# A change to a kernel

A Trainium2 kernel in Tile. Each change is traced through the code before it is run; then its result is given, and at the end why.

## The inputs

From the reference program:

~~~python
D_MODEL = 1024
BATCH = 1
SEQ = 512
DEPTH = 2
N_MIXERS = 2
SB_HEADS = 16
SB_HEAD_DIM = D_MODEL // SB_HEADS
Q_BLOCK = 128
D_RNN = (D_MODEL * 5) // 4
LRU_BLOCKS = 10
LRU_BLOCK_W = D_RNN // LRU_BLOCKS
CONV_W = 4
LRU_C = 8.0
D_FF = ((8 * D_MODEL // 3 + 127) // 128) * 128
N_SUB = 3
MACARON_W = 0.5
EPS = 1e-6
N_SB_LAYERS = (DEPTH + 1) // 2
N_LRU_LAYERS = DEPTH // 2
HEAD_DIM = 64
ROPE_THETA = 10000.0
RMS_EPS = 1e-6
N_BRANCH = 3
A_HEADS = 6
A_WIDTH = A_HEADS * HEAD_DIM
A_BLOCK = 256
A_TOPK = 3
A_QCHUNK = 32
B_HEADS = 6
B_WIDTH = B_HEADS * HEAD_DIM
B_KV_DIM = HEAD_DIM
B_TOPK = 256
B_IDX_HEADS = 4
B_IDX_DIM = HEAD_DIM
B_QCHUNK = 128
C_GROUPS = ((128, 1), (512, 4), (2048, 16))
C_SLOTS = 4
C_HEADS = C_SLOTS * len(C_GROUPS)
C_WIDTH = C_SLOTS * HEAD_DIM
C_BLOCK = 128
IN_WIDTH = sum(IN_SPLITS)
IN_OFFSETS = tuple(int(o) for o in np.cumsum(IN_SPLITS)[:-1])
_drawn_inputs = setup_inputs
def setup_inputs(seed=0):
    out = dict(first_inputs(seed))
    for name, value in second_inputs(seed + 1).items():
        if name != "x":
            out[name + "_2"] = value
    return out
def setup_inputs(seed=0):
    import zlib
    import numpy as np
    out = dict(_drawn_inputs(seed))
    spreads = {}
    factors = {'lru_b_r': 5.628, 'norm_g_2': 5.272, 'final_norm_g_2': 2.808}
    for name, (base, spread) in spreads.items():
        noise = np.random.default_rng([zlib.crc32(name.encode()), seed]).standard_normal(out[name].shape)
        drawn = base * np.exp(spread * noise) if base else spread * noise
        out[name] = jnp.asarray(drawn.astype(out[name].dtype))
    for name, factor in factors.items():
        out[name] = (out[name] * factor).astype(out[name].dtype)
    return out
~~~

## The kernel

This version passes the check below. Parts that the changes do not touch are left out, as marked.

~~~python
import contextlib
import heapq
import numpy as np
import concourse.bass as bass
from concourse import mybir
import concourse._compat as _compat
def _warn_once_fixed(msg, *args, **kwargs):
    pass
_compat.warn_once_per_call_stack = _warn_once_fixed
_compat.log.warn_once_per_call_stack = _warn_once_fixed
try:
    bass.log.warn_once_per_call_stack = _warn_once_fixed
except Exception:
    pass
F32 = mybir.dt.float32
F32R = mybir.dt.float32r
I32 = mybir.dt.int32
AF = mybir.ActivationFunctionType
OP = mybir.AluOpType
S = 512
D = 1024
KD = 8
DFF = 2816
KF = 22
DR = 1280
KR = 10
HD = 64
NEG = -1.0e30
FILL = -3.0e38
PICK = -3.3e38
O_AQ, O_AK, O_AV, O_AG = 0, 384, 768, 1152
O_BQ, O_BK, O_BV, O_BG = 1536, 1920, 1984, 2048
O_IQ, O_IK, O_IW = 2432, 2688, 2752
O_CQ, O_CK, O_CV, O_CG, O_MG = 2756, 3524, 4292, 5060, 5316
ROPE = np.concatenate([np.r_[16 * q:16 * q + 16, 32 + 16 * q:48 + 16 * q] for q in range(2)])
def span(a, n=128):
    return np.arange(a, a + n)
def ropecols(*starts):
    return np.concatenate([s + ROPE for s in starts])
def _each(br, *names):
    return [f"{n}{br}{m}" for m in range(KD) for n in names]
HYBRID_ORDER = (
    "idx vab aqk0 aqk1 ag0 aqk2 ag1 ag2 cv0 cqk00 cqk01 cg0 cg1 cv1 mg00 br00 mg01 br01 cqk10 mg02 br02 mg03 br03 "
    "cqk11 mg04 br04 bq0 mg05 br05 cqk20 mg06 br06 bq1 cqk21 mg07 br07 bq2 bg0 bg1 bg2").split()
HYBRID_ORDER += _each(2, "mg") + _each(2, "br") + _each(1, "mg") + _each(1, "br") + [f"out{m}" for m in range(KD)]
PAIRS = "A0 A1 A2 C00 C01 C10 C11 B0 C20 C21 B1 B2".split()
def segments():
    segs = []
    def ffn(l, i, mods):
        gu = [("ffn_w_gu", (l, i), span(128 * f + (DFF if u else 0))) for f in range(KF) for u in (0, 1)]
        jobs = [("gu0", gu[:3], KD)]
        jobs += [(f"gu{j}", [gu[j]], KD) for j in range(3, 2 * KF)]
        jobs += [(f"dn{m}", [("ffn_w_down", (l, i), span(128 * m))], KF) for m in range(KD)]
        segs.append((f"ffn{l}{i}", jobs, mods))
    def mod(l, s, j, a, b):
        return ((l, s, j), a, b)
    ffn(0, 0, [mod(0, 0, 2, 0.0, 0.15), mod(0, 1, 1, 0.15, 0.3), mod(0, 1, 0, 0.3, 0.45), mod(0, 1, 2, 0.45, 0.6),
               mod(0, 2, 1, 0.68, 0.78), mod(0, 2, 0, 0.78, 0.88), mod(0, 2, 2, 0.88, 0.98)])
    def q(p):
        return ("sb_w_qkv", (0,), span(128 * p))
    def k(p):
        return ("sb_w_qkv", (0,), span(D + 128 * p))
    jobs = []
    jobs.append(("v0", [("sb_w_qkv", (0,), span(2 * D, 512))], KD))
    for p in range(8):
        jobs.append((f"qk{p}", [q(p), k(p)], KD))
        if p == 2:
            jobs.append(("v1", [("sb_w_qkv", (0,), span(2 * D + 512, 512))], KD))
    for part in range(2):
        jobs += [(f"wo{part}{m}", [("sb_w_o", (0,), span(128 * m))], range(4 * part, 4 * part + 4)) for m in range(KD)]
    segs.append(("sb", jobs, []))
    ffn(0, 1, [mod(1, 0, 1, 0.05, 0.35), mod(1, 0, 0, 0.35, 0.65), mod(1, 0, 2, 0.65, 0.95)])
    ffn(1, 0, [mod(1, 1, 1, 0.02, 0.2), mod(1, 1, 0, 0.2, 0.4), mod(1, 1, 2, 0.4, 0.6),
               mod(1, 2, 1, 0.68, 0.78), mod(1, 2, 0, 0.78, 0.88), mod(1, 2, 2, 0.88, 0.98)])
    def xb(n):
        return ("lru_w_in", (0,), span(DR + 128 * n))
    jobs = [("xb0", [xb(n) for n in range(4)], KD)]
    order = ["xb4", "ri0", "ri1", "xb5", "ri2", "xb6", "ri3", "ri4", "xb7", "ri5", "xb8", "ri6", "ri7", "xb9", "ri8",
             "ga0", "ri9", "ga1"] + [f"ga{n}" for n in range(2, KR)]
    for o in order:
        n = int(o[2:])
        if o[:2] == "xb":
            jobs.append((o, [xb(n)], KD))
        elif o[:2] == "ga":
            jobs.append((o, [("lru_w_in", (0,), span(128 * n))], KD))
        else:
            jobs.append((o, [("lru_w_r", (0, n), span(0)), ("lru_w_i", (0, n), span(0))], 1))
    wo = [("lru_w_out", (0,), span(128 * m)) for m in range(KD)]
    jobs.append(("wo0", wo[:4], KR))
    jobs += [(f"wo{m}", [wo[m]], KR) for m in range(4, KD)]
    segs.append(("lru", jobs, []))
    ffn(1, 1, [])
    for l in range(2):
        def w(cols):
            return ("w_in_2", (l,), cols)
        jobs = []
        ab = np.concatenate([span(O_AV, 384), span(O_BV, 64), span(O_IW, 4), np.full(60, -1)])
        jobs.append(("idx", [w(ropecols(O_BK, O_IK)), w(ropecols(O_IQ, O_IQ + 64)), w(ropecols(O_IQ + 128, O_IQ + 192))], KD))
        jobs.append(("vab", [w(ab)], KD))
        todo = {}
        for p in range(3):
            todo[f"aqk{p}"] = [w(ropecols(O_AQ + 128 * p, O_AQ + 128 * p + 64)), w(ropecols(O_AK + 128 * p, O_AK + 128 * p + 64))], KD
            todo[f"bq{p}"] = [w(ropecols(O_BQ + 128 * p, O_BQ + 128 * p + 64))], KD
            todo[f"ag{p}"] = [w(span(O_AG + 128 * p))], KD
            todo[f"bg{p}"] = [w(span(O_BG + 128 * p))], KD
            for q in range(2):
                o = 256 * p + 128 * q
                todo[f"cqk{p}{q}"] = [w(ropecols(O_CQ + o, O_CQ + o + 64)), w(ropecols(O_CK + o, O_CK + o + 64))], KD
        for q in range(2):
            todo[f"cv{q}"] = [w(span(O_CV + 256 * q, 256 + 256 * q))], KD
            todo[f"cg{q}"] = [w(span(O_CG + 128 * q))], KD
        for br, (name, kt) in enumerate((("w_br_a_2", 3), ("w_br_b_2", 3), ("w_br_c_2", 2))):
            for m in range(KD):
                todo[f"mg{br}{m}"] = [w(span(O_MG + D * br + 128 * m))], KD
                todo[f"br{br}{m}"] = [(name, (l,), span(128 * m))], kt
        for m in range(KD):
            todo[f"out{m}"] = [("w_out_2", (l,), span(128 * m))], KD
        jobs = jobs[:2] + [(n,) + todo[n] for n in HYBRID_ORDER[2:]]
        segs.append((f"hy{l}", jobs, []))
    return segs
def rows_of(job):
    return range(job[2]) if isinstance(job[2], int) else job[2]
def layout(segs):
    slots, chunk_span = [], []
    for name, jobs, mods in segs:
        a = len(slots)
        for job in jobs:
            for kt in rows_of(job):
                for arr, ix, cols in job[1]:
                    n = len(cols) // 128
                    assert len(slots) % n == 0, (name, job[0])
                    for j in range(n):
                        slots.append((arr, ix, kt, cols[128 * j:128 * j + 128]))
        chunk_span.append((a / 8, len(slots) / 8))
    while len(slots) % 8:
        slots.append(None)
    entries = [("mod", (0, 0, 1), kt) for kt in range(KD)] + [("mod", (0, 0, 0), kt) for kt in range(KD)]
    at = {}
    for (name, jobs, mods), (a, b) in zip(segs, chunk_span):
        for vec, f0, f1 in mods:
            for kt in range(KD):
                c = int(a + (b - a) * (f0 + (f1 - f0) * (kt + 0.5) / KD))
                at.setdefault(c, []).append(("mod", vec, kt))
    for c in range(len(slots) // 8):
        entries.append(("w", slots[8 * c:8 * c + 8]))
        entries += at.get(c, [])
    return entries
def pack(entries, arrays, n=None):
    entries = entries[:n]
    out = np.zeros((len(entries), 128, 1024), np.float32)
    for i, e in enumerate(entries):
        if e[0] == "mod":
            (l, s, j), kt = e[1], e[2]
            c0 = (s * 3 + j) * D
            out[i] = arrays["mod_w"][l, 128 * kt:128 * kt + 128, c0:c0 + D]
            continue
        for j, t in enumerate(e[1]):
            if t is None:
                continue
# ... lines 160 to 164 left out
            keep = cols >= 0
            n_ = int(keep.sum())
            if n_ and (cols[:n_] == cols[0] + np.arange(n_)).all():
                out[i, :, 128 * j:128 * j + n_] = m[:, cols[0]:cols[0] + n_]
# ... lines 169 to 171 left out
VECS = {}
# ... lines 173 to 177 left out
NVEC = _n
def pack_vecs(a):
    cols = [a["c"].reshape(-1), a["mod_b"].reshape(-1), a["norm_g"].reshape(-1), a["final_norm_g"].reshape(-1),
            a["norm_g_2"].reshape(-1), a["final_norm_g_2"].reshape(-1), a["lru_conv_w"].reshape(-1),
            a["lru_conv_b"].reshape(-1), a["lru_b_r"].reshape(-1), a["lru_b_i"].reshape(-1), a["lru_lambda"].reshape(-1)]
    return np.ascontiguousarray(np.concatenate(cols).reshape(NVEC, 128).T)
# ... lines 184 to 200 left out
    for s in range(4):
        sel[s, (s // 2) * 128 + (s % 2) * 64:(s // 2) * 128 + (s % 2) * 64 + 64] = 1.0
    return {
        "k_ident": ident,
        "k_rope": np.concatenate([rc, rs], 1),
        "k_mask": np.concatenate([zero, causal, prev, causal, sub, sel], 1),
        "k_stick": np.concatenate([zero, stick], 1),
    }
CONST_SHAPES = {"k_ident": (128, 128), "k_rope": (128, 1024), "k_mask": (128, 1152), "k_stick": (128, 512)}
class Gen:
    def __init__(self, it):
        self.it = it
        self.done = False
class Kern:
    NSLOT = 76
    RAW = 4
    PAIRS_IN = 3
    FILL = 6, 6
    PACE = {"A": 7.0, "B": 8.0, "C0": 7.0, "C1": 7.0, "C2": 7.0}
    AHEAD = 4
    BANKS = {"mm": 4, "z": 2, "T": 1, "o": 1}
    def __init__(self, tc, io, upto=None):
        self.tc, self.nc, self.io = tc, tc.nc, io
        self.upto = upto
        self.vt = 0.0
        self.heap = []
        self.seq = 0
        self.uid = 0
        self.live = dict.fromkeys(self.BANKS, 0)
        self.lines = {t: [] for t in self.BANKS}
    def spawn(self, it, delay=0.0):
        g = Gen(it)
        if delay <= 0:
            self.step(g)
        else:
            self.seq += 1
            heapq.heappush(self.heap, (self.vt + delay, self.seq, g))
        return g
    def step(self, g):
        try:
            d = next(g.it)
        except StopIteration:
            g.done = True
            return
        self.seq += 1
        heapq.heappush(self.heap, (self.vt + d, self.seq, g))
    def pump(self):
        while self.heap and self.heap[0][0] <= self.vt:
            _, _, g = heapq.heappop(self.heap)
            self.step(g)
    def drain(self, cond=lambda: False):
        while self.heap and not cond():
            self.vt = max(self.vt, self.heap[0][0])
            _, _, g = heapq.heappop(self.heap)
            self.step(g)
    def need(self, cond):
        self.pump()
        if not cond():
            self.drain(cond)
        assert cond()
    def name(self, base):
        self.uid += 1
        return f"{base}_{self.uid}"
    def t(self, base="t", cols=512, dt=F32):
        return self.arena.tile([128, cols], dt, name=self.name(base), tag="t", bufs=self.NSLOT)
    def wide(self):
        return self.arena.tile([128, 1664], F32R, name=self.name("wide"), tag="wide", bufs=4)
    def tiny(self, base="s", cols=16, dt=F32):
        return self.small.tile([128, cols], dt, name=self.name(base), tag="s", bufs=40)
    def bank(self, tag):
        self.need(lambda: self.live[tag] < self.BANKS[tag])
        self.live[tag] += 1
        return self.psum.tile([128, 512], F32, name=self.name(tag), tag=tag, bufs=self.BANKS[tag])
    def get(self, tag):
        me = object()
        line = self.lines[tag]
        line.append(me)
        while line[0] is not me or self.live[tag] >= self.BANKS[tag]:
            yield 0.2
        line.pop(0)
        return self.bank(tag)
    def rel(self, tag, n=1):
        self.live[tag] -= n
    def mm(self, out, lhsT, rhs, start, stop, cost=None):
        if cost is None:
            n = 1
            for x in rhs.shape[1:]:
                n *= x
            cost = max(0.119, n * 0.00042)
            if lhsT.dtype == F32:
                cost = max(0.23, n * 0.00168)
        self.nc.tensor.matmul(out, lhsT, rhs, start=start, stop=stop, skip_group_check=True)
        self.vt += cost
    def transpose(self, out, in_):
        self.nc.tensor.transpose(out, in_, self.ident[:in_.shape[0], :in_.shape[0]])
        self.vt += 0.119
    def split(self, src, base="h", engine=None):
        h = self.t(base + "H", dt=F32R)
        self.nc.scalar.copy(h, src)
        l = self.t(base + "L", dt=F32R)
        (engine or self.nc.vector).tensor_tensor(l, src, h.bitcast(F32), OP.subtract)
        return h, l
    def stream_init(self, entries):
        self.entries = entries
        self.e_dma = 0
        self.e_conv = 0
        self.raws = {}
        self.parts = {}
        self.slot = 0
        self.w_conv = 0
        self.acc = {}
        self.full = set()
        self.pool_low = 0.0
        self.pool_credit = 0.0
    def stream_dma(self):
        while self.e_dma < len(self.entries) and self.e_dma < self.e_conv + self.RAW:
            raw = self.wpool.tile([128, 1024], F32, name=self.name("raw"), tag="raw", bufs=self.RAW)
            self.nc.sync.dma_start(raw, self.io["ws"][self.e_dma])
            self.raws[self.e_dma] = raw
            self.e_dma += 1
    def stream_step(self):
# ... lines 322 to 325 left out
        if e[0] == "mod":
# ... lines 327 to 329 left out
            c = self.cact[:, kt:kt + 1]
            for j, a in enumerate(self.acc[vec]):
                w = raw[:, 512 * j:512 * j + 512]
                if kt == 0:
# ... lines 334 to 338 left out
        else:
            for j in range(2):
                w = raw[:, 512 * j:512 * j + 512]
                h = self.wpool.tile([128, 512], F32R, name=self.name("wh"), tag="wh", bufs=self.AHEAD + 1)
                l = self.wpool.tile([128, 512], F32R, name=self.name("wl"), tag="wl", bufs=self.AHEAD + 1)
                self.nc.scalar.copy(h, w)
                self.pool_credit += self.pool_low
                eng = nc.vector
                if self.pool_credit >= 1.0:
# ... lines 348 to 354 left out
    def ahead(self, c):
        while self.w_conv < c + 1 + self.AHEAD and self.e_conv < len(self.entries):
            self.stream_step()
    def take(self, n):
        c, o = divmod(self.slot, 4)
        self.ahead(c)
        self.parts.pop(c - 1, None)
        self.slot += n
        h, l = self.parts[c]
        return h[:, 128 * o:128 * (o + n)], l[:, 128 * o:128 * (o + n)]
    def job(self, name):
        j = self.jobs.pop(0)
        assert j[0] == name, (j[0], name)
        return j
    def proj(self, name, mov, tag="mm"):
        job = self.job(name)
        n = len(job[1])
        rows = list(rows_of(job))
        ps = [self.bank(tag) for _ in range(n)]
        for i, kt in enumerate(rows):
            xh, xl = mov(kt)
            for j in range(n):
                wh, wl = self.take(1)
                self.mm(ps[j], wh, xh, i == 0, False)
                self.mm(ps[j], wh, xl, False, False)
                self.mm(ps[j], wl, xh, False, i == len(rows) - 1)
                self.pump()
        return ps
    def proj_tok(self, name, stat, banks):
        job = self.job(name)
        n = len(job[1][0][2])
        for kt in range(KD):
            wh, wl = self.take(n // 128)
            for b in range(4):
                out, first = banks[b]
                sh, sl = stat(kt, b)
                self.mm(out, sh, wh, first and kt == 0, False)
                self.mm(out, sh, wl, False, False)
                self.mm(out, sl, wh, False, kt == KD - 1)
                self.pump()
    def mod_mm(self, vec, ps, col):
        a = self.acc.pop(vec)
        for m in range(KD):
            self.mm(ps[:, col + m:col + m + 1], a[m // 4][:, 128 * (m % 4):128 * (m % 4) + 128], self.ones[:, 0:1], col + m == 0, True)
            yield
    def mod_end(self, vec, ps, m=0):
        l, s, j = vec
        nc = self.nc
        if vec not in self.mods:
            self.mods[vec] = self.modp.tile([128, 8], F32, name=self.name("mod"), tag="mod", bufs=10)
        n = ps.shape[1]
        out = self.mods[vec][:, m:m + n]
        nc.vector.tensor_tensor(out, ps, self.vec("mod_b", 8 * (9 * l + 3 * s + j) + m, n), OP.add)
        if j == 1:
            nc.vector.scalar_tensor_tensor(out, out, 1.0, self.vec("norm_g", 8 * (3 * l + s) + m, n), OP.add, OP.mult)
        elif j == 2:
            nc.vector.tensor_scalar(out, out, 1.0, 1.0 if s == 1 else 0.5, OP.add, OP.mult)
    def mod_vec(self, vec):
        ps = self.bank("T")
        a = self.acc.pop(vec)
        for m in range(KD):
            self.mm(ps[:, m:m + 1], a[m // 4][:, 128 * (m % 4):128 * (m % 4) + 128], self.ones[:, 0:1], m == 0, True)
        self.mod_end(vec, ps[:, 0:8])
        self.rel("T")
    def vec(self, name, a=0, n=None):
        o, w = VECS[name]
        return self.vecs[:, o + a:o + a + (w - a if n is None else n)]
    def square(self, m):
        nc = self.nc
        for key in range(2 if self.twice else 1):
            q = self.t("sq" if m == 0 else "sqt")
            if key:
                nc.scalar.activation(q, self.x[m], AF.Square, scale=self.vec("final_norm_g", m, 1))
            elif m == KD - 1 or self.quick:
                nc.scalar.activation(q, self.x[m], AF.Square)
            else:
                nc.gpsimd.tensor_tensor(q, self.x[m], self.x[m], OP.mult)
            if m == 0:
                self.sq[key] = q
            elif m == KD - 1:
                self.sq[key, "last"] = q
            else:
                nc.gpsimd.tensor_tensor(self.sq[key], self.sq[key], q, OP.add)
    def colsum(self, ps, col, tile, first):
        for b in range(4):
            self.mm(ps[:, col + b:col + b + 1], tile[:, 128 * b:128 * b + 128], self.ones[:, 0:1], first and b == 0, True)
    def rsqrt(self, v):
        nc = self.nc
        i = self.tiny("ri", 4, I32)
        nc.vector.tensor_scalar(i, v.bitcast(I32), 1, None, OP.logical_shift_right)
        y = self.tiny("ry", 4)
        nc.vector.tensor_scalar(y.bitcast(I32), i, -1.0, float(0x5F3759DF), OP.mult, OP.add)
        t = self.tiny("rt", 4)
        for _ in range(3):
            nc.vector.tensor_tensor(t, y, y, OP.mult)
            nc.vector.scalar_tensor_tensor(t, t, -0.5, v, OP.mult, OP.mult)
            nc.vector.scalar_tensor_tensor(y, t, 1.5, y, OP.add, OP.mult)
        return y
    def spread(self, y, tag):
        d = self.t("diag")
        for b in range(4):
            self.nc.vector.tensor_scalar(d[:, 128 * b:128 * b + 128], self.ident, y[:, b:b + 1], None, OP.mult)
        ps = self.bank(tag)
        return d, ps
    def spread_mm(self, d, ps):
        for b in range(4):
            self.mm(ps[:, 128 * b:128 * b + 128], self.ones, d[:, 128 * b:128 * b + 128], b == 0, True)
    def mean_eps(self, st):
        v = self.tiny("v", 4)
        self.nc.vector.tensor_scalar(v, st, 1.0 / D, 1e-6, OP.mult, OP.add)
        return v
# ... lines 466 to 471 left out
        for _ in range(self.FILL[0]):
# ... lines 473 to 479 left out
        for _ in range(self.FILL[1]):
# ... lines 481 to 494 left out
        def fill():
            yield from self.mod_mm(scale, ps, 0)
            yield from self.mod_mm(shift, ps, 8)
# ... lines 498 to 510 left out
    def last_norm(self):
        nc = self.nc
        st, (y,) = self.stats()
        self.rel("z")
        d, bc = self.spread(y, "o")
        self.spread_mm(d, bc)
        g = self.vec("final_norm_g_2")
        for m in range(KD):
            o = self.t("out")
            nc.vector.scalar_tensor_tensor(o, self.x[m], g[:, m:m + 1], bc, OP.mult, OP.mult)
            nc.sync.dma_start(self.io["out"][m], o)
        self.rel("o")
# ... lines 523 to 538 left out
    def whole(self, m):
        nc = self.nc
        self.square(m)
        if self.gain is not None:
# ... lines 543 to 549 left out
            d = self.dram.tile([128, 512], F32, name=self.name("xd"), tag="xd", bufs=2 * KD)
            nc.sync.dma_start(d, self.x[m])
            self.xd.append(d)
    def hmov(self, kt):
        return self.h[kt]
    def ffn(self, l, i):
        nc = self.nc
        s = 2 * i
        act = {}
        wide = [self.wide() for _ in range(4)]
        low = [wide[f // 3][:, 512 * (f % 3):512 * (f % 3) + 512] for f in range(12)]
        def evac(f, g, u):
            sg = self.t("sg")
            nc.scalar.activation(sg, g, AF.Silu)
            yield 0.7
            a = self.t("a")
            nc.vector.tensor_tensor(a, sg, u, OP.mult)
            self.rel("mm", 2)
            yield 0.8
            h = self.t("aH", dt=F32R)
            nc.scalar.copy(h, a)
            yield 0.8
            lo = low[f] if f < 12 else self.t("aL", dt=F32R)
            nc.vector.tensor_tensor(lo, a, h.bitcast(F32), OP.subtract)
            act[f] = (h, lo)
        g, u, nxt = self.proj("gu0", self.hmov)
        self.spawn(evac(0, g, u))
        j = 3
        while j < 2 * KF:
            g = nxt
            u, = self.proj(f"gu{j}", self.hmov)
            self.spawn(evac(j // 2, g, u))
            j += 1
            if j < 2 * KF:
                nxt, = self.proj(f"gu{j}", self.hmov)
                j += 1
        self.h = None
        def mov(kt):
            self.need(lambda: kt in act)
            return act[kt]
        gate = self.mod_of((l, s, 2))
        for m in range(KD):
            ps, = self.proj(f"dn{m}", mov)
            nc.vector.scalar_tensor_tensor(self.x[m], ps, gate[:, m:m + 1], self.x[m], OP.mult, OP.add)
            self.rel("mm")
            self.whole(m)
    def mod_of(self, vec):
        if vec not in self.mods:
            self.mod_vec(vec)
        return self.mods[vec]
    def stack_q(self, h, l):
        out = []
        for e in range(2):
            t = self.t("qs", dt=F32R)
            self.nc.sync.dma_start(t[0:64, :].bitcast(F32), h[64 * e:64 * e + 64, :].bitcast(F32))
            self.nc.sync.dma_start(t[64:128, :].bitcast(F32), h[64 * e:64 * e + 64, :].bitcast(F32))
            out.append(t)
        lo = self.t("ql", dt=F32R)
        self.nc.sync.dma_start(lo[0:64, :].bitcast(F32), l[64:128, :].bitcast(F32))
        return list(zip(out, (l, lo)))
    def stack_k(self, h, l):
        out = []
        for e in range(2):
            t = self.t("ks", dt=F32R)
            self.nc.sync.dma_start(t[0:64, :].bitcast(F32), h[64 * e:64 * e + 64, :].bitcast(F32))
            self.nc.sync.dma_start(t[64:128, :].bitcast(F32), l[64 * e:64 * e + 64, :].bitcast(F32))
            out.append(t)
        return out
    def score(self, z, q, k, qs, ks, first):
        self.mm(z, q[0][:, qs], k[:, ks], first, False)
        self.mm(z, q[1][0:64, qs], k[0:64, ks], False, True)
    def join(self, out, ps, e, view=lambda ap: (ap, ap)):
        nc = self.nc
        tmp = self.t("jt")
        a, b = 64 * e, 64 - 64 * e
        nc.scalar.copy(tmp[a:a + 64, :], ps[b:b + 64, :])
        yield 0.8
        nc.vector.tensor_tensor(out(a), tmp[a:a + 64, :], ps[a:a + 64, :], OP.add)
        self.rel("o")
        yield 0.8
    def evac_t(self, ps, moves):
        nc = self.nc
        def dst(t, o, n, step):
            if n == 1 or step == 1:
                return t[:, 128 * o:128 * (o + n)]
            v = t[:, 128 * o:128 * (o + step * (n - 1) + 1)]
            ap = [list(q) for q in v.ap]
            return bass.AP(tensor=v.tensor, offset=v.offset, ap=[ap[0], [128 * step, n], [1, 128]])
        def src(c, n, step):
            v = ps[:, c:c + 128 * n]
            return v if n == 1 or step == 1 else v.rearrange("p (n k) -> p n k", n=n)
# ... lines 641 to 646 left out
    def pack_pair(self, e, o):
        return [[(e, 0), (e, 2)], [(e, 3)], [(e, 1), (o, 1)], [(o, 0), (o, 2)], [(o, 3)]]
    def causal_evac(self, ps, pack):
        moves = []
        c = 0
        for head, b in pack:
            if head not in self.pt:
                self.pt[head] = [self.wide(), self.wide()]
                self.left[head] = 4
            moves.append((c, b + 1, self.pt[head], b, 3))
            c += 128 * (b + 1)
        return self.evac_t(ps, moves)
    def causal_pv(self, head, v):
        ps = yield from self.get("o")
        pt = self.pt.pop(head)
        for kt in range(4):
            for part in range(2):
                self.mm(ps[:, 128 * kt:512], v(kt), pt[part][:, 512 * kt:512 * kt + 512 - 128 * kt], kt == 0 and part == 0, True)
        return ps
    def stick(self):
        nc = self.nc
        mask = self.t("stick")
        nc.sync.dma_start(mask, self.io["k_stick"])
        V = {}
        def v_evac(group, ps):
            for b in range(4):
                for j in range(2):
                    V[2 * group + j, b] = vt = self.t("v", dt=F32R)
                    v4 = vt.rearrange("p (h a d) -> p h a d", h=4, a=2)
                    src = ps[b][:, 256 * j:256 * j + 256].rearrange("p (h d) -> p h d", h=4)
                    nc.scalar.copy(v4[:, :, 0, :], src)
                    yield 0.4
                    nc.vector.tensor_tensor(v4[:, :, 1, :], src, v4[:, :, 0, :].bitcast(F32), OP.subtract)
                    yield 0.4
                self.rel("mm")
        def stat(kt, b):
            return self.h[kt][0][:, 128 * b:128 * b + 128], self.h[kt][1][:, 128 * b:128 * b + 128]
        heads, O, outs = {}, {}, {}
        self.pt, self.left = {}, {}
        queue = []
        def qk_evac(p, qp, kp):
            qh = self.t("qH", dt=F32R)
            nc.scalar.copy(qh, qp)
            yield 0.7
            ql = self.t("qL", dt=F32R)
            nc.vector.tensor_tensor(ql, qp, qh.bitcast(F32), OP.subtract)
            self.rel("mm")
            kh = self.t("kH", dt=F32R)
            nc.scalar.copy(kh, kp)
            yield 0.8
            kl = self.t("kL", dt=F32R)
            nc.vector.tensor_tensor(kl, kp, kh.bitcast(F32), OP.subtract)
            self.rel("mm")
            qs = self.stack_q(qh, ql)
            yield 0.8
            ks = self.stack_k(kh, kl)
            yield 6.0
            for e in range(2):
                heads[2 * p + e] = (qs[e], ks[e])
            for pk in self.pack_pair(2 * p, 2 * p + 1):
                queue.append(pk)
        def unit(pk):
            z = yield from self.get("z")
            c = 0
            segs = []
            for head, b in pk:
                w = 128 * (b + 1)
                self.score(z[:, c:c + w], *heads[head], slice(128 * b, 128 * b + 128), slice(0, w), c == 0)
                segs.append((head, b, c, w))
                c += w
            keep = self.t("keep")
            nc.scalar.activation(keep, z, AF.Sigmoid, scale=-0.125)
            beta = self.t("beta")
            nc.scalar.activation(beta, z, AF.Sigmoid, scale=0.125)
            self.rel("z")
            yield 1.5
            R = self.t("R")
            for head, b, c, w in segs:
                dg = beta[:, c + w - 128:c + w]
                nc.gpsimd.affine_select(dg, dg, [[-1, 128]], OP.is_gt, 0.0, base=0, channel_multiplier=1)
                nc.vector.tensor_tensor_scan(R[:, c:c + w][:, ::-1], keep[:, c:c + w][:, ::-1],
                                             mask[:, 512 - w:512][:, ::-1], 1.0, op0=OP.mult, op1=OP.max)
            yield 1.5
            for head, b, c, w in segs:
                nc.vector.tensor_tensor(beta[:, c:c + w - 1], beta[:, c:c + w - 1], R[:, c + 1:c + w], OP.mult)
            yield 0.9
            T = yield from self.get("T")
            for i in range(4):
                self.transpose(T[:, 128 * i:128 * i + 128], beta[:, 128 * i:128 * i + 128])
            yield from self.causal_evac(T, pk)
            yield 1.0
            for head, b, c, w in segs:
                self.left[head] -= 1
                if self.left[head] == 0:
                    self.spawn(pv(head))
        def pv(head):
            e = head % 2
            ps = yield from self.causal_pv(head, lambda kt: V[head // 4, kt][:, 128 * (head % 4):128 * (head % 4) + 128])
            if e == 0:
                outs[head // 2] = self.t("osum")
            out = outs[head // 2]
            yield 0.1
            yield from self.join(lambda a: out[a:a + 64, :], ps, e)
            if e == 1:
                O[head // 2] = out
        def driver():
            while len(O) < 8:
                if queue:
                    self.spawn(unit(queue.pop(0)))
                    yield 3.1
                else:
                    yield 0.5
        banks = [self.bank("mm") for _ in range(4)]
        self.proj_tok("v0", stat, [(b, True) for b in banks])
        self.spawn(v_evac(0, banks))
        self.spawn(driver())
        for p in range(8):
            qp, kp = self.proj(f"qk{p}", self.hmov)
            self.spawn(qk_evac(p, qp, kp))
            if p == 2:
                banks = [self.bank("mm") for _ in range(4)]
                self.proj_tok("v1", stat, [(b, True) for b in banks])
                self.spawn(v_evac(1, banks))
        self.h = None
        gate = self.mod_of((0, 1, 2))
        parts = {}
        def mov(kt):
            self.need(lambda: kt in O)
            if kt not in parts:
                parts[kt] = self.split(O[kt], "o")
            return parts[kt]
        self.quick = True
        for part in range(2):
            for m in range(KD):
                ps, = self.proj(f"wo{part}{m}", mov)
                nc.vector.scalar_tensor_tensor(self.x[m], ps, gate[:, m:m + 1], self.x[m], OP.mult, OP.add)
                self.rel("mm")
                if part:
                    self.square(m)
        self.quick = False
        self.drain()
    def lru_consts(self):
        nc = self.nc
        lam = self.vec("lam")
        t = [self.const.tile([128, KR], F32, name=f"lru{i}") for i in range(6)]
        nc.scalar.activation(t[0], lam, AF.Abs)
        nc.scalar.activation(t[0], t[0], AF.Exp, scale=-1.0)
        nc.scalar.activation(t[0], t[0], AF.Ln, bias=1.0)
        nc.vector.tensor_scalar(t[1], lam, -1.0, 0.0, OP.mult, OP.max)
        nc.vector.tensor_tensor(t[1], t[1], t[0], OP.add)
        nc.vector.tensor_scalar(t[2], t[1], 0.5 * 8.0, None, OP.mult)
        nc.vector.tensor_scalar(t[3], t[2], -1.0, None, OP.mult)
        nc.vector.tensor_scalar(t[4], self.vec("b_r"), 0.5, None, OP.mult)
        nc.vector.tensor_scalar(t[5], self.vec("b_i"), 0.5, None, OP.mult)
        self.sp4, self.nsp4, self.hbr, self.hbi = t[2:]
    def lru(self):
        nc = self.nc
        xc, xs, a_, om, ix, y = {}, {}, {}, {}, {}, {}
        gates = {}
# ... lines 806 to 840 left out
        def beta(n):
            nc.scalar.activation(om[n], om[n], AF.Sqrt)
            yield 1.0
            nc.vector.scalar_tensor_tensor(ix[n], ix[n], 0.5, om[n], OP.mult, OP.mult)
            nc.vector.tensor_tensor_scan(om[n], a_.pop(n), ix[n], 0.0, op0=OP.mult, op1=OP.add)
# ... lines 846 to 859 left out
        def second():
            self.need(lambda: len(om) == KR)
            bs = [self.spawn(beta(n)) for n in range(KR)]
            self.need(lambda: all(b.done for b in bs))
        for n, ps in enumerate(self.proj("xb0", self.hmov)):
            self.spawn(conv(n, ps))
        late = []
        for name in [j[0] for j in self.jobs]:
            n = int(name[2:])
            if name[:2] == "xb":
                ps, = self.proj(name, self.hmov)
                self.spawn(conv(n, ps))
            elif name[:2] == "ri":
                self.need(lambda: n in xs)
                r, i = self.proj(name, lambda kt: xs[n], "z")
                xs.pop(n)
                self.spawn(gate_ri(n, r, i))
            elif name[:2] == "ga":
                ps, = self.proj(name, self.hmov)
                if n < 2:
                    late.append((n, ps))
                    if n == 1:
                        second()
                        for q in late:
                            self.spawn(out(*q))
                else:
                    self.spawn(out(n, ps))
            else:
                if name == "wo0":
                    self.h = None
                gate = self.mod_of((1, 1, 2))
                def mov(kt):
                    self.need(lambda: kt in y)
                    return y[kt]
                for j, ps in enumerate(self.proj(name, mov)):
                    m = n + j
                    nc.vector.scalar_tensor_tensor(self.x[m], ps, gate[:, m:m + 1], self.x[m], OP.mult, OP.add)
                    self.rel("mm")
                    self.square(m)
    def hybrid_consts(self):
        nc = self.nc
        self.causal, m, self.sel = (self.t("hc", w) for w in (512, 384, 256))
        nc.sync.dma_start(self.causal, self.io["k_mask"][:, 0:512])
        nc.sync.dma_start(m, self.io["k_mask"][:, 512:896])
        nc.sync.dma_start(self.sel, self.io["k_mask"][:, 896:1152])
        self.band, self.sub = m[:, 0:256], m[:, 256:384]
# ... lines 906 to 923 left out
    DILATED = (lambda t: t.rearrange("p (i r) -> p r i", r=4), lambda t: t.rearrange("p (r i) -> p r i", r=4))
    VIEWS = (None, DILATED, DILATED)
    def softmax(self, pk, key, mask, store=None, normal=True):
        nc = self.nc
        z = (yield from self.get("z"))
        T = self.t("T")
        n = len(pk)
        mx, sm = self.tiny("mx"), self.tiny("sm")
        segs = []
        c = 0
        for i, (head, b, ks) in enumerate(pk):
            w = ks.stop - ks.start
            q, k = key(head)
            self.score(z[:, c:c + w], q, k, slice(128 * b, 128 * b + 128), ks, i == 0)
            at = (mx[:, i:i + 1], sm[:, i:i + 1]) if store is None else store(head, b)
            segs.append((c, w, at))
            nc.vector.tensor_tensor_reduce(T[:, c:c + w], z[:, c:c + w], mask(head, b, w), 1.0, -3.0e38, OP.add, OP.max,
                                           accum_out=at[0])
            c += w
# ... lines 943 to 946 left out
        else:
            for i, (_, _, at) in enumerate(segs):
                nc.vector.tensor_scalar(nm[:, i:i + 1], at[0], -0.125, None, OP.mult)
        yield 1.3
        for i, (c, w, at) in enumerate(segs):
            nc.scalar.activation(T[:, c:c + w], T[:, c:c + w], AF.Exp, scale=0.125, bias=nm[:, i:i + 1], accum_out=at[1])
        yield 1.3
# ... lines 954 to 963 left out
    def hybrid(self, l):
# ... lines 965 to 970 left out
        self.pool_low = 0.5
# ... lines 972 to 976 left out
        iq, ik, iw, V, amask = {}, {}, {}, {}, {}
# ... lines 978 to 982 left out
        sl4 = stat_l.rearrange("p (b c) -> p b c", b=4)
        def stat(kt, b):
            return self.h[kt][0][:, 128 * b:128 * b + 128], self.h[kt][1][:, 128 * b:128 * b + 128]
        def stat_dilated(kt, b):
            return tuple(t.rearrange("p (i r) -> p r i", r=4)[:, b, :] for t in self.h[kt])
        def factors():
# ... lines 989 to 1005 left out
            yd = self.dram.tile([4, 128], F32, name=self.name("yd"), tag="yd", bufs=2)
            y2 = self.iwp.tile([128, 12], F32, name=self.name("y2"), tag="y2", bufs=2)
# ... lines 1008 to 1012 left out
        def idx_evac(ps):
            kh, kl = yield from self.rope(ps[0])
            bk, ikk = self.stack_k(kh, kl)
            k_["B"] = bk
            ik[0] = ikk
            for j in (1, 2):
                h, lo = yield from self.rope(ps[j])
                a, b = self.stack_q(h, lo)
                iq[2 * j - 2], iq[2 * j - 1] = a, b
            yield 5.0
            iq["ready"] = True
        def v_evac(ps, tags, heads, key):
            for b in range(4):
                y = inv["dilated" if key == "C1" else "token"][:, b:b + 1]
                tiles = []
                for j in range(0, heads, 4):
                    n = min(4, heads - j)
                    vt = self.t("v", 128 * n, F32R)
                    v4 = vt.rearrange("p (h a d) -> p h a d", h=n, a=2)
                    src = ps[b][:, 64 * j:64 * (j + n)].rearrange("p (h d) -> p h d", h=n)
                    nc.scalar.activation(v4[:, :, 0, :], src, AF.Identity, scale=y)
                    yield 0.4
                    nc.vector.scalar_tensor_tensor(v4[:, :, 1, :], src, y, v4[:, :, 0, :].bitcast(F32), OP.mult, OP.subtract)
                    tiles.append(vt)
                    yield 0.4
                if key == "AB":
                    iw[b] = self.iwp.tile([128, 4], F32, name=self.name("iw"), tag="iw", bufs=8)
                    nc.scalar.activation(iw[b], ps[b][:, 448:452], AF.Identity, scale=inv["sixteenth"][:, b:b + 1])
                V[key, b] = tiles
                if tags[b]:
                    self.rel(tags[b])
        def pair_evac(kind, j, qp, kp, view=None):
            qh, ql = yield from self.rope(qp, view)
            if kp is not None:
                kh, kl = yield from self.rope(kp, view)
            while waiting[0] != f"{kind}{j}":
                yield 1.0
            qs = self.stack_q(qh, ql)
# ... lines 1051 to 1098 left out
        def keyed(hd):
            return q_[hd], k_[hd]
        def causal_mask(hd, b, w):
            if hd[0] == "B" and b:
                return amask[b][:, 0:w]
            return self.causal[:, 512 - w:512]
        def causal_unit(pk):
            ps = yield from self.softmax([(hd, b, slice(0, 128 * (b + 1))) for hd, b in pk], keyed, causal_mask)
            yield from self.causal_evac(ps, pk)
            yield 1.0
            for hd, b in pk:
                self.left[hd] -= 1
                if self.left[hd] == 0:
                    self.spawn(causal_out(hd))
# ... lines 1113 to 1127 left out
        def c_mask(hd, b, w):
            if hd[0] == "C2":
                return self.sub
            if w == 256:
                return self.band
            return self.causal[:, 384:512]
        def c_store(hd, b):
            c = 32 * int(hd[0][1]) + hd[1]
            return sm4[:, b, c:c + 1], sl4[:, b, c:c + 1]
        def c_keys(hd, b):
            if hd[0] == "C0" and b:
                return slice(128 * b - 128, 128 * b + 128)
            return slice(128 * b, 128 * b + 128)
# ... lines 1141 to 1190 left out
        def mixture():
# ... lines 1192 to 1206 left out
            R = slice(0, 4)
# ... lines 1208 to 1238 left out
        def gate_evac(kind, j, ps):
            g = self.t("g")
            nc.vector.tensor_tensor(g, ps, inv["row"], OP.mult)
            self.rel("mm")
            yield 0.8
            th = self.t("th")
            nc.scalar.activation(th, g, AF.Tanh, scale=0.5)
            yield 0.8
            nc.vector.scalar_tensor_tensor(th, th, 1.0, g, OP.add, OP.mult)
            gsil[kind, j] = th
            yield from arrive(kind, j)
        def arrive(kind, j):
            if (kind, j) in gsil and (kind, j) in outs:
                o, g = outs.pop((kind, j)), gsil.pop((kind, j))
                nc.vector.scalar_tensor_tensor(o, o, 0.5, g, OP.mult, OP.mult)
                yield 0.8
                h = self.t("yH", dt=F32R)
                nc.scalar.copy(h, o)
                yield 0.8
                lo = self.t("yL", dt=F32R)
                nc.vector.tensor_tensor(lo, o, h.bitcast(F32), OP.subtract)
                Y[kind, j] = (h, lo)
        def ready(kind):
            if kind == "B" and len(amask) < 3:
                return False
            return ("AB" if kind in "AB" else "C0" if kind == "C0" else "C1", 3) in V
        def driver():
            while True:
                if queue and ready(queue[0][1][0][0][0]):
                    f, pk = queue.pop(0)
                    self.spawn(f(pk))
                    yield self.PACE[pk[0][0][0]]
                else:
                    if not waiting and not queue:
                        return
                    yield 0.5
# ... lines 1275 to 1278 left out
        banks = [self.bank(t) for t in tags]
# ... lines 1280 to 1286 left out
        def finished():
            return sum(done.values())
        def reload():
            self.xd = xd
            self.load_x()
            if "x" in inv:
                g = self.vec("final_norm_g")
                for m in range(KD):
                    nc.vector.scalar_tensor_tensor(self.x[m], self.x[m], g[:, m:m + 1], inv["x"], OP.mult, OP.mult)
            if l == 0:
                self.gain, self.hname = self.vec("norm_g_2", 8, 8), "g"
        def mg_evac(br, m, ps):
            th = self.t("sig")
            nc.vector.tensor_tensor(th, ps, inv["row"], OP.mult)
            self.rel("mm")
            yield 0.8
            nc.scalar.activation(th, th, AF.Tanh, scale=0.5)
            sig[br, m] = th
# ... lines 1305 to 1323 left out
        BR = (("A", 3), ("B", 3), ("C", 2))
# ... lines 1325 to 1358 left out
        def mov(kt):
            self.need(lambda: type(merged[kt]) is tuple)
            return merged[kt]
# ... lines 1362 to 1367 left out
    def load_x(self):
        self.x = []
        for m in range(KD):
            x = self.t("x")
            self.nc.sync.dma_start(x, self.xd[m])
            self.x.append(x)
        self.xd = []
    def run(self):
        tc, nc = self.tc, self.nc
        with contextlib.ExitStack() as es:
            ent = es.enter_context
            self.const = ent(tc.tile_pool(name="const", bufs=1))
            self.modp = ent(tc.tile_pool(name="modp", bufs=1))
            self.small = ent(tc.tile_pool(name="small", bufs=1))
            self.iwp = ent(tc.tile_pool(name="iwp", bufs=1))
            self.wpool = ent(tc.tile_pool(name="wpool", bufs=1))
            self.arena = ent(tc.tile_pool(name="arena", bufs=1))
            self.psum = ent(tc.tile_pool(name="psum", bufs=1, space=bass.MemoryType.PSUM))
            self.dram = ent(tc.tile_pool(name="dram", bufs=1, space=bass.MemoryType.DRAM))
            self.body()
    def body(self):
# ... lines 1389 to 1397 left out
        self.vecs = self.const.tile([128, NVEC], F32, name="vecs")
        nc.sync.dma_start(self.vecs, self.io["vecs"])
        self.ident = self.const.tile([128, 128], F32, name="ident")
        nc.sync.dma_start(self.ident, self.io["k_ident"])
        self.ones = self.const.tile([128, 128], F32, name="ones")
        nc.gpsimd.memset(self.ones, 1.0)
        self.cact = self.const.tile([128, 8], F32, name="cact")
# ... lines 1405 to 1414 left out
        def shown(name):
            if self.upto == name:
                for m in range(KD):
                    nc.sync.dma_start(self.io["out"][m], self.x[m])
                return True
        for l in range(2):
            for i in range(2):
                self.norm(l, 2 * i)
                self.jobs = self.segs[f"ffn{l}{i}"]
                if (l, i) == (1, 1):
                    self.twice = True
                    self.gain = self.modp.tile([128, 8], F32, name="gain")
# ... lines 1427 to 1448 left out
def kernel(**inputs):
# ... lines 1450 to 1460 left out
    io = {n: nc.dram_tensor(n, v.shape, mybir.dt.from_np(v.dtype), kind="ExternalInput").ap() for n, v in arrays.items()}
    io["out"] = nc.dram_tensor("out", (KD, 128, S), F32, kind="ExternalOutput").ap()
# ... lines 1463 to 1468 left out
~~~

## The check

Each version is built for the chip and then run in the instruction-level simulator with its race detector on. The run must end, and the outputs must be finite and agree with the reference within bounds. A version can fail by a data race, a semaphore race, a deadlock, NaN or inf, wrong values, a read of memory that it has not written, or a refusal by the build. The simulator fills memory that was never written with NaN and refuses most reads of bytes that still belong to an earlier tile. Tile gives a tile its slot at its first write; tiles of one tag take their slots in the order in which the code first writes them, while other ready work may be reordered; a deadlock over slots is found when the kernel is built. The race detector takes semaphore waits and drains, with what follows from them, as order. Queue order serves between TensorE's matmuls and transposes, except in the row-tile case below; on another engine it does not order a compute instruction's write after an earlier compute instruction's read, whatever the distance. It also counts as data races, when nothing orders them, two engines on one PSUM bank and 32-partition quadrant, reads included; two matmuls from different row tiles of one tiling mode into one bank and quadrant; and two Pool instructions in which different Q7 cores both read or both write the same 16 partitions, the cores being counted from each operand's start partition. A wait on an engine's compute instruction covers its earlier compute instructions. Most reads of SBUF or PSUM bytes last written under another tensor's name are refused, padding included.

## Change 1, to the kernel above

~~~diff
--- before.py
+++ after.py
@@ -44,6 +44,8 @@
     "cqk11 mg04 br04 bq0 mg05 br05 cqk20 mg06 br06 bq1 cqk21 mg07 br07 bq2 bg0 bg1 bg2").split()
 HYBRID_ORDER += _each(2, "mg") + _each(2, "br") + _each(1, "mg") + _each(1, "br") + [f"out{m}" for m in range(KD)]
 PAIRS = "A0 A1 A2 C00 C01 C10 C11 B0 C20 C21 B1 B2".split()
+STICK_ORDER = "qk0 qk1 v0 qk2 qk3 v1 qk4 qk5 qk6 qk7".split()
+STICK_PARTS = range(0, 5), range(5, 7), range(7, 8)
 def segments():
     segs = []
     def ffn(l, i, mods):
@@ -61,13 +63,14 @@
     def k(p):
         return ("sb_w_qkv", (0,), span(D + 128 * p))
     jobs = []
-    jobs.append(("v0", [("sb_w_qkv", (0,), span(2 * D, 512))], KD))
-    for p in range(8):
-        jobs.append((f"qk{p}", [q(p), k(p)], KD))
-        if p == 2:
-            jobs.append(("v1", [("sb_w_qkv", (0,), span(2 * D + 512, 512))], KD))
-    for part in range(2):
-        jobs += [(f"wo{part}{m}", [("sb_w_o", (0,), span(128 * m))], range(4 * part, 4 * part + 4)) for m in range(KD)]
+    for o in STICK_ORDER:
+        n = int(o[-1])
+        if o[0] == "v":
+            jobs.append((o, [("sb_w_qkv", (0,), span(2 * D + 512 * n, 512))], KD))
+        else:
+            jobs.append((o, [q(n), k(n)], KD))
+    for part, pairs in enumerate(STICK_PARTS):
+        jobs += [(f"wo{part}{m}", [("sb_w_o", (0,), span(128 * m))], pairs) for m in range(KD)]
     segs.append(("sb", jobs, []))
     ffn(0, 1, [mod(1, 0, 1, 0.05, 0.35), mod(1, 0, 0, 0.35, 0.65), mod(1, 0, 2, 0.65, 0.95)])
     ffn(1, 0, [mod(1, 1, 1, 0.02, 0.2), mod(1, 1, 0, 0.2, 0.4), mod(1, 1, 2, 0.4, 0.6),
@@ -216,7 +219,7 @@
     RAW = 4
     PAIRS_IN = 3
     FILL = 6, 6
-    PACE = {"A": 7.0, "B": 8.0, "C0": 7.0, "C1": 7.0, "C2": 7.0}
+    PACE = {"S": 4.2, "A": 7.0, "B": 8.0, "C0": 7.0, "C1": 7.0, "C2": 7.0}
     AHEAD = 4
     BANKS = {"mm": 4, "z": 2, "T": 1, "o": 1}
     def __init__(self, tc, io, upto=None):
@@ -741,6 +744,8 @@
                     self.spawn(pv(head))
         def pv(head):
             e = head % 2
+            while (head // 4, 3) not in V:
+                yield 0.5
             ps = yield from self.causal_pv(head, lambda kt: V[head // 4, kt][:, 128 * (head % 4):128 * (head % 4) + 128])
             if e == 0:
                 outs[head // 2] = self.t("osum")
@@ -753,20 +758,20 @@
             while len(O) < 8:
                 if queue:
                     self.spawn(unit(queue.pop(0)))
-                    yield 3.1
+                    yield self.PACE["S"]
                 else:
                     yield 0.5
-        banks = [self.bank("mm") for _ in range(4)]
-        self.proj_tok("v0", stat, [(b, True) for b in banks])
-        self.spawn(v_evac(0, banks))
         self.spawn(driver())
-        for p in range(8):
-            qp, kp = self.proj(f"qk{p}", self.hmov)
-            self.spawn(qk_evac(p, qp, kp))
-            if p == 2:
+        self.pool_low = 0.5
+        for name in STICK_ORDER:
+            n = int(name[-1])
+            if name[0] == "v":
                 banks = [self.bank("mm") for _ in range(4)]
-                self.proj_tok("v1", stat, [(b, True) for b in banks])
-                self.spawn(v_evac(1, banks))
+                self.proj_tok(name, stat, [(b, True) for b in banks])
+                self.spawn(v_evac(n, banks))
+            else:
+                qp, kp = self.proj(name, self.hmov)
+                self.spawn(qk_evac(n, qp, kp))
         self.h = None
         gate = self.mod_of((0, 1, 2))
         parts = {}
@@ -776,14 +781,15 @@
                 parts[kt] = self.split(O[kt], "o")
             return parts[kt]
         self.quick = True
-        for part in range(2):
+        for part in range(len(STICK_PARTS)):
             for m in range(KD):
                 ps, = self.proj(f"wo{part}{m}", mov)
                 nc.vector.scalar_tensor_tensor(self.x[m], ps, gate[:, m:m + 1], self.x[m], OP.mult, OP.add)
                 self.rel("mm")
-                if part:
+                if part == len(STICK_PARTS) - 1:
                     self.square(m)
         self.quick = False
+        self.pool_low = 0.0
         self.drain()
     def lru_consts(self):
         nc = self.nc
~~~

### Trace

1. Hunks in order.
- Constants: `STICK_ORDER` and `STICK_PARTS` (ranges 0..4, 5..6, 7).
- `segments`: the order of the weight slots of segment "sb", with `wo` in three parts.
- `PACE` gains "S": 4.2.
- `pv`: a poll `while (head // 4, 3) not in V: yield 0.5` before `causal_pv`. It touches the V tiles (tag "t"), bank "o" and the wide tiles.
- Driver pace 3.1 becomes 4.2. The driver is spawned before any projection, and v0 moves behind qk1, v1 behind qk3.
- `pool_low` is 0.5 during the segment and 0.0 at its end.
- The output loop has three parts, with `square` in the last.

2. Weight stream. Does the 512-column job stay aligned? ffn00 takes 44*8 + 8*22 = 528 slots. qk0 and qk1 add 32, so v0 starts at 560, and 560 % 4 = 0. v0 takes 32 slots, qk2 and qk3 take 32, and v1 starts at 624, also a multiple of 4. The `assert len(slots) % n == 0` holds, and `take(4)` gets o = 0. The `wo` total is 8*(5+2+1) = 64 slots, as 2*8*4 was. The job names pop in the order of the same list. Closed.

3. Output parts. Each of kt 0..7 occurs once over the three ranges. `i == 0` starts and `i == len(rows) - 1` stops a group; part 2 has one row, where start comes on the first matmul and stop on the third. x[m] accumulates three products, and `square` follows the last addition. Closed.

4. `pool_low` = 0.5. The Pool lines in `stream_step` are partly left out. The operands visible there, raw, h and l, come from `wpool` in SBUF, which Pool may access. The Trainium skill's PSUM page forbids Pool only on PSUM, and none is visible here. No fault shown.

5. Driver before projections. The queue is empty and `len(O) < 8`, so it yields 0.5 repeatedly. `self.pt` and `self.left` are set before. Harmless.

6. When does head 0 reach `pv`? A matmul with 512 columns costs 0.215, and `proj` pumps after three, so every 0.645. qk0 ends near 10.3. `qk_evac` passes its yields of 0.7, 0.8, 0.8 and 6.0, and queues five packs near 20.6. Head 0 is in packs 1, 2 and 3 ((e,0),(e,2); (e,3); (e,1)). At 4.2 a unit, rounded up by pumps, the third starts near 30, and its own yields put the end near 38. So `pv(0)` starts near 38.

7. When is V there? v0 needs four mm banks, so it begins after `qk_evac(1)` releases its two, near 23. It runs 8*4 groups of 0.645 = 20.6, plus the cost of the units. It ends well past 44, and only then is `v_evac(0)` spawned. Block b = 3 comes 12 yields later. So `pv(0)` polls for many steps before. The new wait is really used, and its exactness matters.

8. What does `(0, 3) in V` prove? The writer is:
`V[2 * group + j, b] = vt = self.t("v", dt=F32R)`
`nc.scalar.copy(v4[:, :, 0, :], src)`
`yield 0.4`
`nc.vector.tensor_tensor(v4[:, :, 1, :], src, ..., OP.subtract)`
The key is put in before any write. The step that puts it in issues the high half, then yields, and the low half (a = 1) is issued only in the next step. The key thus proves the high half alone. In the hybrid's `v_evac`, by contrast, `V[key, b] = tiles` stands after both halves.

9. Can `pv(0)` step inside that gap? The first two blocks of `v_evac(0)` run while qk2 waits for banks in `drain`. After two releases `proj` goes on, and b = 2 and b = 3 are stepped by `pump`. Generators are pushed at the current vt plus their yield. Let a pump happen at vt = p: `v_evac` is pushed for p+0.4 and `pv(0)` for p+0.5. The next pump is at s = p+0.645 or later, and both are due. `v_evac` is popped first, being earlier: it enters V[0,3], issues the high copy and is pushed for s+0.4. `pv(0)`, due p+0.5 = s-0.145, is popped next in the same pump, before s+0.4. It finds the key.

10. Does `get("o")` delay it? Every earlier reader of bank "o" in this segment is itself a `pv`, and all of them are waiting. Head 0 came first, its line is empty and live is 0, so `get` returns without a yield. `causal_pv` then issues all eight matmuls at once, kt = 3 included:
`self.mm(ps[:, 128 * kt:512], v(kt), pt[part]...)`
with `v(3)` = V[0,3][:, 0:128]. These 128 columns are `(h a d)` for head 0: 64 high and 64 low. Columns 64..127 have no writer issued so far.

11. Does Tile repair that? Dependencies follow the traced order. The matmul depends on the high copy. The later `tensor_tensor` becomes a write after this read, and is held behind the matmul. So the read of the low half precedes its write on every schedule. The slot is one of 76 of tag "t", used earlier by other tiles since ffn00; its low columns hold bytes last written under another name. A read of those is refused. The matmul reads all 128 stationary columns, so nothing masks them.

12. Could small shifts in vt avoid the gap? `pv` misses if it was last stepped within 0.1 before the step that enters the key. Pumps lie at least 0.645 apart, and `v_evac`'s smaller yield places it ahead of `pv` in a pump. Work of units between two pops can shift this for one trip, but more heads wait too: head 1 reads the same key, finishing near 48.

13. Wide slots. Heads 0 and 1 hold all four wide slots while waiting, and head 2's evacuation may be traced before `pv(0)`. Is that a cycle at build? The blocked write waits for `pv(0)`'s matmuls. These need V, pt of head 0 and bank "o", none of which comes from head 2's evacuation. T has one bank, but `pv` uses none, and ready work may be reordered. The t tiles of the next units traced before V[0,3] (keep, beta, R) wait on z. No cycle is visible, though `evac_t` and the scheduler's full order are partly left out, so some chance of a deadlock stays.

14. Tag "t" live count: the slower pace lets more stacked pairs accumulate, about six tiles each, near the 76 slots with x, h and V. The total cannot be formed exactly; it is a lesser risk.

15. Weighing. The stream order, output parts and Pool share close. The wait in `pv` tests a key entered one step before the low half of that V tile is issued, and the pump order makes head 0 read it in this gap. A slot deadlock is possible but not shown. The forecast is a refused read of bytes that the V tile has not written.

Verdict before the run: it reads memory that it has not written, or goes out of bounds (chance of passing: 10 in 100).

### Result

The version read memory that it had not written, or went out of bounds.

~~~text
RuntimeError: Attempt to read data for sbuf tensor v_781_3715 (id: 714) accessed memory that's potentially conflicting with
  - kL_684_3297 (line 268, 
~~~

## Trying a fix

Steps 8 to 11 found this fault. The message, cut after "(line 268,", refuses a read of `v_781_3715` whose bytes still belong to `kL_684_3297`, an earlier tile of tag "t". The repair must enter the key only after the low half is issued; the hybrid's `v_evac` already does so.

~~~diff
--- before.py
+++ after.py
@@ -675,5 +675,5 @@
             for b in range(4):
                 for j in range(2):
-                    V[2 * group + j, b] = vt = self.t("v", dt=F32R)
+                    vt = self.t("v", dt=F32R)
                     v4 = vt.rearrange("p (h a d) -> p h a d", h=4, a=2)
                     src = ps[b][:, 256 * j:256 * j + 256].rearrange("p (h d) -> p h d", h=4)
@@ -681,4 +681,5 @@
                     yield 0.4
                     nc.vector.tensor_tensor(v4[:, :, 1, :], src, v4[:, :, 0, :].bitcast(F32), OP.subtract)
+                    V[2 * group + j, b] = vt
                     yield 0.4
                 self.rel("mm")
~~~

With the key behind both writes, `(head // 4, 3) in V` proves that all four blocks are fully issued, since `b` rises in order. No tile, bank or slot is added. The waiting `pv` moves later by about one step, so more units may be traced before it, with the four wide slots and the 76 "t" slots held. The failed version got through the build with nearly that order, so a deadlock there is a modest risk. Chance of passing: 82 in 100.

The patched version passed the check.

The run confirms that entering the key behind the subtract ends the refused read, and that the later start of `pv` brings no slot deadlock in this check; the patched version was not run on a chip. It is a cure: the low half is now issued before any waiting `pv` can read the tile. No part of the change is given up. The hybrid's printed `v_evac` needs no mending.

## Why change 1 failed

A Python key tells a polling generator only what has been traced by the first yield, pump, `drain` or `spawn` after its entry, and Tile orders conflicting accesses as they are traced. It can therefore not place a write that is traced later in front of an earlier read of the same bytes. The first half of this comes from the code, the refusal from the check's text.

The passing kernel had no test on V: v0 was projected before qk0, so its evacuation ended long before any `pv`.

A chip would be harmed too (not run): the subtract is traced after the matmul, so Tile keeps it behind, and old kL values enter the sum as V's low part.

The trace in hindsight. Step 8 decided it; steps 9 to 11 followed it to the refused read, and both runs agree.

Step 9 is false in "The next pump is at s = p+0.645 or later" and step 12 in "Pumps lie at least 0.645 apart": that holds between the pumps inside `proj`, but `bank` calls `need`, which also pumps, with no matmul between. Step 10 passes over the same pump when `get` ends in `self.bank(tag)`. Neither alters the gap.

The counts 528, 560, 624, 64 slots and 12 yields recount correctly.

The first result settles step 13: the program was built and ran, so no slot cycle was found, nor a lack of slots from step 14. The patched version keeps the same pace and wide slots, and it passed. Steps 4 and 13 leaned on left-out lines of `stream_step` and `evac_t`.

To carry over. When a change makes a consumer poll for a key that a generator enters, check that the key is entered after the last write of the tile is issued. An earlier entry is safe if no yield, pump, `drain` or `spawn` lies between it and that write.
